# Sharing the weight low-part split between the vector engine and GpSimd for the QKV and output-projection units, with the pool bands built later and the tensor engine's attention loop reordered

A Trainium2 kernel in raw Bass, reviewed for correctness before it was run.

## The reference

~~~python
import math
import jax, jax.numpy as jnp
from jax import lax
import numpy as np
D_MODEL = 1024
BATCH = 1
SEQ = 256
DEPTH = 2
PLE_DIM = 256
N_MIXERS = 2
N_EVEN = (DEPTH + 1) // 2
N_ODD = DEPTH // 2
DH = 64
N_HEADS = D_MODEL // (2 * DH)
QK_WIDTH = N_HEADS * 2 * DH
V_WIDTH = N_HEADS * 2 * DH
QKV_WIDTH = 2 * QK_WIDTH + V_WIDTH
ATTN_SCALE = 1.0 / math.sqrt(DH)
ROPE_THETA = 10000.0
Q_BLOCK = 128
POOL_WINDOWS = (2, 4, 8, 16)
N_GROUPS = len(POOL_WINDOWS)
GROUP_W = D_MODEL // N_GROUPS
D_FF = 2816
N_EXPERTS = 8
TOP_K = 2
D_FF_EXPERT = 3584
RMS_EPS = 1e-6
kernel_name = "hybrid_diffattn_pool_moe_ple"
def rms_norm(x, g, eps=RMS_EPS):
    xf = x.astype(jnp.float32)
    y = xf * lax.rsqrt(jnp.mean(xf * xf, axis=-1, keepdims=True) + eps)
    return (y * g.astype(jnp.float32)).astype(x.dtype)
def rope_tables(seq, dim):
    inv = 1.0 / (ROPE_THETA ** (jnp.arange(0, dim, 2, dtype=jnp.float32) / dim))
    ang = jnp.arange(seq, dtype=jnp.float32)[:, None] * inv[None, :]
    return jnp.cos(ang), jnp.sin(ang)
def apply_rope(x, cos, sin):
    c = cos[None, :, None, None, :].astype(x.dtype)
    s = sin[None, :, None, None, :].astype(x.dtype)
    x1, x2 = jnp.split(x, 2, axis=-1)
    return jnp.concatenate([x1 * c - x2 * s, x2 * c + x1 * s], axis=-1)
def diff_attention(xn, w_qkv, w_o, q_norm, k_norm, lq1, lk1, lq2, lk2, subln_g, lam_init):
    B, S, _ = xn.shape
    qkv = xn @ w_qkv
    q, k, v = jnp.split(qkv, [QK_WIDTH, 2 * QK_WIDTH], axis=-1)
    q = q.reshape(B, S, N_HEADS, 2, DH)
    k = k.reshape(B, S, N_HEADS, 2, DH)
    v = v.reshape(B, S, N_HEADS, 2 * DH)
    cos, sin = rope_tables(S, DH)
    q = apply_rope(rms_norm(q, q_norm), cos, sin)
    k = apply_rope(rms_norm(k, k_norm), cos, sin)
    lam = (jnp.exp(jnp.sum(lq1.astype(jnp.float32) * lk1.astype(jnp.float32)))
           - jnp.exp(jnp.sum(lq2.astype(jnp.float32) * lk2.astype(jnp.float32)))
           + lam_init)
    outs = []
    for blk in range(S // Q_BLOCK):
        q0 = blk * Q_BLOCK
        q1 = q0 + Q_BLOCK
        qb = q[:, q0:q1]
        kb = k[:, :q1]
        vb = v[:, :q1]
        s = jnp.einsum('bqhcd,bkhcd->bhcqk', qb, kb).astype(jnp.float32) * ATTN_SCALE
        mask = jnp.arange(q1)[None, :] <= jnp.arange(q0, q1)[:, None]
        s = jnp.where(mask, s, -jnp.inf)
        a = jax.nn.softmax(s, axis=-1)
        a = a[:, :, 0] - lam * a[:, :, 1]
        outs.append(jnp.einsum('bhqk,bkhe->bqhe', a.astype(vb.dtype), vb))
    o = jnp.concatenate(outs, axis=1)
    o = rms_norm(o, subln_g) * (1.0 - lam_init)
    return o.reshape(B, S, V_WIDTH) @ w_o
def pool_mixer(xn, w_pool, b_pool, scale):
    B, S, D = xn.shape
    xg = xn.reshape(B, S, N_GROUPS, GROUP_W).astype(jnp.float32)
    csum = jnp.cumsum(xg, axis=1)
    t = jnp.arange(S)
    outs = []
    for g, w in enumerate(POOL_WINDOWS):
        cg = csum[:, :, g]
        prev = jnp.pad(cg, ((0, 0), (w, 0), (0, 0)))[:, :S]
        cnt = jnp.minimum(t + 1, w).astype(jnp.float32)[None, :, None]
        outs.append((cg - prev) / cnt - xg[:, :, g])
    y = jnp.stack(outs, axis=2).astype(xn.dtype)
    y = jnp.einsum('bsgc,gce->bsge', y, w_pool) + b_pool
    return y.reshape(B, S, D) * scale
def swiglu(xn, w_gate, w_up, w_down):
    return (jax.nn.silu(xn @ w_gate) * (xn @ w_up)) @ w_down
def moe_swiglu(xn, w_router, w_gate, w_up, w_down):
    logits = (xn @ w_router).astype(jnp.float32)
    top_v, top_i = lax.top_k(logits, TOP_K)
    top_w = jax.nn.softmax(top_v, axis=-1)
    gates = jnp.sum(jax.nn.one_hot(top_i, N_EXPERTS, dtype=jnp.float32) * top_w[..., None], axis=-2)
    out = jnp.zeros_like(xn)
    for e in range(N_EXPERTS):
        ye = swiglu(xn, w_gate[e], w_up[e], w_down[e])
        out = out + gates[..., e:e + 1].astype(xn.dtype) * ye
    return out
def setup_inputs(seed: int = 0) -> dict:
    key = jax.random.key(seed)
    ks = iter(jax.random.split(key, 40))
    f32 = jnp.float32
    def w(shape, fan_in):
        return jax.random.normal(next(ks), shape, f32) * (fan_in ** -0.5)
    def gain(shape):
        return 1.0 + 0.02 * jax.random.normal(next(ks), shape, f32)
    return {
        "x": jax.random.normal(next(ks), (BATCH, SEQ, D_MODEL), f32),
        "p": jax.random.normal(next(ks), (DEPTH, BATCH, SEQ, PLE_DIM), f32),
        "norm_mix": gain((DEPTH, D_MODEL)),
        "norm_ffn": gain((DEPTH, D_MODEL)),
        "norm_ple": gain((DEPTH, D_MODEL)),
        "attn_w_qkv": w((N_EVEN, D_MODEL, QKV_WIDTH), D_MODEL),
        "attn_w_o": w((N_EVEN, V_WIDTH, D_MODEL), V_WIDTH),
        "attn_q_norm": gain((N_EVEN, DH)),
        "attn_k_norm": gain((N_EVEN, DH)),
        "attn_lambda_q1": 0.1 * jax.random.normal(next(ks), (N_EVEN, DH), f32),
        "attn_lambda_k1": 0.1 * jax.random.normal(next(ks), (N_EVEN, DH), f32),
        "attn_lambda_q2": 0.1 * jax.random.normal(next(ks), (N_EVEN, DH), f32),
        "attn_lambda_k2": 0.1 * jax.random.normal(next(ks), (N_EVEN, DH), f32),
        "attn_subln": gain((N_EVEN, 2 * DH)),
        "pool_w": w((N_ODD, N_GROUPS, GROUP_W, GROUP_W), GROUP_W),
        "pool_b": 0.02 * jax.random.normal(next(ks), (N_ODD, N_GROUPS, GROUP_W), f32),
        "pool_scale": 1.0 + 0.1 * jax.random.normal(next(ks), (N_ODD, D_MODEL), f32),
        "ffn_w_gate": w((N_EVEN, D_MODEL, D_FF), D_MODEL),
        "ffn_w_up": w((N_EVEN, D_MODEL, D_FF), D_MODEL),
        "ffn_w_down": w((N_EVEN, D_FF, D_MODEL), D_FF),
        "moe_router": w((N_ODD, D_MODEL, N_EXPERTS), D_MODEL),
        "moe_w_gate": w((N_ODD, N_EXPERTS, D_MODEL, D_FF_EXPERT), D_MODEL),
        "moe_w_up": w((N_ODD, N_EXPERTS, D_MODEL, D_FF_EXPERT), D_MODEL),
        "moe_w_down": w((N_ODD, N_EXPERTS, D_FF_EXPERT, D_MODEL), D_FF_EXPERT),
        "ple_w_proj": w((DEPTH, PLE_DIM, D_MODEL), PLE_DIM),
        "ple_w_gate": w((DEPTH, D_MODEL, D_MODEL), D_MODEL),
    }
def reference(x, p, norm_mix, norm_ffn, norm_ple,
              attn_w_qkv, attn_w_o, attn_q_norm, attn_k_norm,
              attn_lambda_q1, attn_lambda_k1, attn_lambda_q2, attn_lambda_k2, attn_subln,
              pool_w, pool_b, pool_scale,
              ffn_w_gate, ffn_w_up, ffn_w_down,
              moe_router, moe_w_gate, moe_w_up, moe_w_down,
              ple_w_proj, ple_w_gate):
    h = x
    for i in range(DEPTH):
        j = i // 2
        xn = rms_norm(h, norm_mix[i])
        if i % N_MIXERS == 0:
            lam_init = 0.8 - 0.6 * math.exp(-0.3 * i)
            mix = diff_attention(xn, attn_w_qkv[j], attn_w_o[j], attn_q_norm[j], attn_k_norm[j],
                                 attn_lambda_q1[j], attn_lambda_k1[j],
                                 attn_lambda_q2[j], attn_lambda_k2[j], attn_subln[j], lam_init)
        else:
            mix = pool_mixer(xn, pool_w[j], pool_b[j], pool_scale[j])
        h = h + mix
        xn = rms_norm(h, norm_ffn[i])
        if i % 2 == 0:
            ff = swiglu(xn, ffn_w_gate[j], ffn_w_up[j], ffn_w_down[j])
        else:
            ff = moe_swiglu(xn, moe_router[j], moe_w_gate[j], moe_w_up[j], moe_w_down[j])
        h = h + ff
        gate = jax.nn.sigmoid(rms_norm(h, norm_ple[i]) @ ple_w_gate[i])
        h = h + gate * (p[i].astype(h.dtype) @ ple_w_proj[i])
    return h
_drawn_inputs = setup_inputs
def setup_inputs(seed=0):
    import zlib
    import numpy as np
    out = dict(_drawn_inputs(seed))
    spreads = {}
    factors = {'norm_ple': 200.0,
     'attn_q_norm': 2.793,
     'attn_lambda_q1': 2.957,
     'attn_lambda_k1': 6.682,
     'attn_subln': 3.013,
     'pool_b': 19.354,
     'norm_ffn': 3.566,
     'attn_lambda_k2': 3.128,
     'pool_scale': 3.483}
    for name, (base, spread) in spreads.items():
        noise = np.random.default_rng([zlib.crc32(name.encode()), seed]).standard_normal(out[name].shape)
        drawn = base * np.exp(spread * noise) if base else spread * noise
        out[name] = __import__('jax').numpy.asarray(drawn.astype(out[name].dtype))
    for name, factor in factors.items():
        out[name] = (out[name] * factor).astype(out[name].dtype)
    return out
~~~

## The kernel before

This version passed the check below.

Parts that the change does not touch are left out, as marked.

~~~python
from contextlib import ExitStack
import concourse.bass as bass
from concourse import mybir
F32 = mybir.dt.float32
F32R = mybir.dt.float32r
I32 = mybir.dt.int32
U32 = mybir.dt.uint32
ALU = mybir.AluOpType
ACT = mybir.ActivationFunctionType
AX_X = mybir.AxisListType.X
P = 128
SEQ = 256
TT = SEQ // P
D = 1024
KD = D // P
DH = 64
HEADS = D // (2 * DH)
SUB = 2 * HEADS
NE = 8
FF = 2816
FE = 3584
PLE = 256
EPS = 1e-6
LAM_INIT = 0.2
SCALE = DH ** -0.5
MASKED = -1e30
UNIT = 2048
RAW = 7
SPLIT = 3
AHEAD = 2
U_QKV = 0
U_WO = 12
U_FFN = 16
JF = FF // 256
U_PLE0 = U_FFN + 3 * JF
U_POOL = U_PLE0 + 5
U_MOE = U_POOL + 1
FB = FE // 512
PER_EXPERT = 6 * FB
U_TURN = U_MOE + PER_EXPERT - 2
SLOTS = P
def trunk(nc, dram):
    ctx = ExitStack()
    with ctx:
        def sb(name, shape, dt=F32):
            return ctx.enter_context(nc.sbuf_tensor(name, shape, dt))
        def sem(name):
            return ctx.enter_context(nc.semaphore(name))
# ... lines 49 to 99 left out
        ps = ctx.enter_context(nc.psum_tensor("ps", [P, 8, 512], F32))
# ... lines 101 to 110 left out
        lam_in = tmp[:, D + P:D + P + 4 * DH].rearrange("p (a d) -> p a d", a=4)
        lam_prod = tmp[:, D + P + 4 * DH:D + P + 6 * DH].rearrange("p (a d) -> p a d", a=2)
        band = tmp[:, 3 * 512:3 * 512 + SEQ]
        squares = tmp[:, 0:D]
        turned = [tmp[:, D:D + 512], tmp[:, D + 512:2 * D]]
        probs = tmp[:, 0:3 * 512].rearrange("p (b n) -> p b n", b=3)
        probs_t = tmp[:, 3 * 512:4 * 512].rearrange("p (b n) -> p b n", b=2)
        logits_t = tmp[0:NE, 0:SEQ]
        hidden = tmp[:, 0:512]
        silu = tmp[:, 512:1024]
        sig = [tmp[:, 1024:1536], tmp[:, 1536:2048]]
        landed = [sem(f"landed{i}") for i in range(RAW)]
        (hi_ready, lo_ready, unit_used,
         x_landed, p_landed, gain_landed0, gain_landed1, small_landed, scale_landed, bias_landed, consts_ready,
         dve_chain, pool_chain, tile0_used, counts_inverted, bands_ready,
         p_transposed, p_hi_ready, p_lo_ready,
         squares_ready, mean_ready, rstd_ready, xs_ready, xs_transposed, xt_hi_ready, xt_lo_ready,
         resid_ready, block_copied,
         rope_g_ready, qk_squares, qk_mean, qk_rstd, qk_normed, qk_half, qk_rotated, qk_transposed, qk_t_copied,
         lam_summed, lam_exp, lam_ready,
         first_scores, scores_ready, shift_ready, exp_ready, probs_ready, probs_transposed, probs_t_copied,
         av_ready, av_copied,
         o_squares, o_mean, o_rstd, o_normed, o_transposed, o_hi_ready, o_lo_ready,
         silu_ready, hidden_ready, hidden_transposed, ht_hi_ready, ht_lo_ready, sig_ready, projected,
         pooled, pool_hi, pool_lo,
         router_hi_ready, router_lo_ready, routed, logits_t_ready, logits_ready, gap_ready, gap_exp, mask_ready, counted, more_ready,
         rows_hi, rows_lo,
         pick_ready, gathered, xe_hi_ready, xe_lo_ready, pick_transposed, pick_t_copied,
         y_hi_ready, y_lo_ready, scattered, added, stored) = (sem(n) for n in """
         hi_ready lo_ready unit_used
         x_landed p_landed gain_landed0 gain_landed1 small_landed scale_landed bias_landed consts_ready
         dve_chain pool_chain tile0_used counts_inverted bands_ready
         p_transposed p_hi_ready p_lo_ready
         squares_ready mean_ready rstd_ready xs_ready xs_transposed xt_hi_ready xt_lo_ready
         resid_ready block_copied
         rope_g_ready qk_squares qk_mean qk_rstd qk_normed qk_half qk_rotated qk_transposed qk_t_copied
         lam_summed lam_exp lam_ready
         first_scores scores_ready shift_ready exp_ready probs_ready probs_transposed probs_t_copied
         av_ready av_copied
         o_squares o_mean o_rstd o_normed o_transposed o_hi_ready o_lo_ready
         silu_ready hidden_ready hidden_transposed ht_hi_ready ht_lo_ready sig_ready projected
         pooled pool_hi pool_lo
# ... lines 153 to 156 left out
        gain_landed = [gain_landed0, gain_landed1]
        def raw_slot(u):
            return raw[:, u % RAW, :]
        def load_wait(eng, u, k=0):
            eng.wait_ge(landed[u % RAW], 16 * (u // RAW + 1) + 16 * (PER_EXPERT // RAW) * k)
        def split_hi(u, k=0):
            load_wait(nc.scalar, u, k)
            if u >= SPLIT:
                nc.scalar.wait_ge(unit_used, u - SPLIT + 1 + PER_EXPERT * k)
            nc.scalar.activation(w_hi[:, u % SPLIT, :], raw_slot(u), ACT.Copy).then_inc(hi_ready, 1)
        def split_lo(u, k=0):
            nc.vector.wait_ge(hi_ready, u + 1 + PER_EXPERT * k)
            nc.vector.tensor_tensor(w_lo[:, u % SPLIT, :], raw_slot(u), w_hi[:, u % SPLIT, :].bitcast(F32),
                                    ALU.subtract).then_inc(lo_ready, 1)
        def load(eng, u, view, k=0):
            if u >= RAW:
                eng.wait_ge(lo_ready, u - RAW + 1 + PER_EXPERT * k)
            dst = raw_slot(u).rearrange("p (c n) -> p c n", c=view.shape[1])
            eng.dma_start(dst, view).then_inc(landed[u % RAW], 16)
        def product(out, x, w, first, last):
            nc.tensor.matmul(out, x[0], w[0], start=first, stop=False)
            nc.tensor.matmul(out, x[0], w[1], start=False, stop=False)
            return nc.tensor.matmul(out, x[1], w[0], start=False, stop=last)
        def weights(u, c, n0, n, width):
            at = c * width + n0
            return w_hi[:, u % SPLIT, at:at + n], w_lo[:, u % SPLIT, at:at + n]
        def acts(c, tt):
            at = c * SEQ + tt * P
            return a_hi[:, at:at + P], a_lo[:, at:at + P]
        block = ctx.enter_context(nc.Block())
        @block.sync
        def _(sp):
# ... lines 189 to 207 left out
            for j in range(JF):
                if j == 2:
                    sp.wait_ge(o_transposed, 4)
                    load_gain(1)
                    load_gain(2)
                    sp.dma_start(scale_bc, dram["pool_scale"][0].partition_broadcast(P)).then_inc(scale_landed, 16)
                    sp.dma_start(bias_row, dram["pool_b"][0].rearrange("g e -> (g e)").unsqueeze(0)).then_inc(bias_landed, 16)
                if j == 5:
                    load_gain(3)
# ... lines 217 to 223 left out
            u += 1
            def load_ple(layer, u, k=0):
                load(sp, u, chunks(dram["ple_w_proj"][layer], 0, 2, 0, D), k)
                for n in range(4):
# ... lines 228 to 264 left out
                sp.dma_start(out[:, tt, cols], resid[:, tt, cols]).then_inc(stored, 16)
            sp.wait_ge(stored, 64)
        def dense_group(j):
            return U_FFN if j == 0 else U_FFN - 1 + 3 * j
        def dense_down(j):
            return U_PLE0 - 1 if j == JF - 1 else dense_group(j + 1) + 2
        def turn_unit(t0, f):
            return U_TURN + PER_EXPERT * (t0 - 1) + 6 * f + (2 if t0 == 0 and f == 0 else 0)
        XT_OF = {0: 0, 1: 1, 2: 2, 4: 3, 5: 4}
        NORM_BANKS = {n: (3, 4, 5, 6) if n == 5 else (4, 5, 6, 7) for n in XT_OF}
        PROJ_BANKS = ((0, 1, 2, 3), (0, 1, 2, 7))
        GATE_BANKS = ((4, 5, 6, 7), (3, 4, 5, 6))
        BUFS = 3
        RESID_TILE = {1: (3, 4), 2: (2, 4), 3: (3, 4), 4: (2, 4)}
        xs_flat = xs[:, :, :].rearrange("p t n -> p (t n)")
        def quarter(a, tt, b):
            return a[:, :].rearrange("p (c s) -> p c s", c=KD)[:, 4 * b:4 * b + 4, tt * P:(tt + 1) * P]
        def bank4(bank):
            return ps[:, bank, :].rearrange("p (c s) -> p c s", c=4)
        def pool_half(y, a, g):
            return (y if g < 2 else a)[:, 512 * (g % 2):512 * (g % 2) + 512]
        HEAD_TILES = TT * HEADS
        def keys_of(i):
            return P * (i // HEADS + 1)
        @block.tensor
        def _(pe):
            def unit(u, k=0):
                pe.wait_ge(lo_ready, u + 1 + PER_EXPERT * k)
            def transpose_norm(n):
                k = XT_OF[n]
                for q in range(4):
                    tt, b = q // 2, q % 2
                    pe.wait_ge(xs_ready, 4 * n + q + 1)
                    for c in range(4):
                        last = nc.tensor.transpose(ps[:, NORM_BANKS[n][q], c * P:(c + 1) * P],
                                                   xs[:, tt, (4 * b + c) * P:(4 * b + c + 1) * P], ident[:, :])
                    last.then_inc(xs_transposed, 1)
            def block512(u, half, banks, k=0, norm=None, early=False):
                unit(u, k)
                for tt in range(TT):
# ... lines 305 to 309 left out
                    if early and tt == 0:
                        last.then_inc(tile0_used, 1)
                last.then_inc(unit_used, 1)
            def project(layer, tt, u):
                for half in range(2):
                    for c in range(2):
# ... lines 316 to 319 left out
                return last
            def gates(layer, u, k=0):
                for n in range(4):
                    half = n // 2
# ... lines 324 to 344 left out
            for s in range(2):
                pe.wait_ge(qk_rotated, 2 * (s + 1))
                pe.wait_ge(block_copied, 8)
                for pair in range(4):
# ... lines 349 to 355 left out
                    last.then_inc(qk_transposed, 1)
            def score(i, c):
                qt, h, nk = i // HEADS, i % HEADS, keys_of(i)
                at, rows = 256 * c, slice(DH * c, DH * c + DH)
                nc.tensor.matmul(ps[:, i % BUFS, at:at + nk], q_t[rows, h, qt * P:(qt + 1) * P],
                                 qkv[rows, 0:qt + 1, h * P:(h + 1) * P], start=True, stop=False)
                return nc.tensor.matmul(ps[:, i % BUFS, at + nk - P:at + nk], ident[:, :], causal[:, :],
                                        start=False, stop=True)
            pe.wait_ge(block_copied, 12)
            pe.wait_ge(qk_t_copied, 8)
            for i in range(HEAD_TILES + 6):
                if i < HEAD_TILES:
                    if i >= BUFS:
                        pe.wait_ge(exp_ready, 2 * (i - BUFS + 1))
                    score(i, 0).then_inc(first_scores, 1)
                if 2 <= i < HEAD_TILES + 2:
                    j = i - 2
                    pe.wait_ge(probs_ready, j + 1)
                    if j >= 2:
                        pe.wait_ge(probs_t_copied, j - 1)
                    for kc in range(keys_of(j) // P):
                        last = nc.tensor.transpose(ps[:, 4 + j % 2, kc * P:(kc + 1) * P],
                                                   probs[:, j % BUFS, kc * P:(kc + 1) * P], ident[:, :])
                    last.then_inc(probs_transposed, 1)
                if i < HEAD_TILES:
                    pe.wait_ge(first_scores, i + 1)
                    score(i, 1).then_inc(scores_ready, 1)
                if 3 <= i < HEAD_TILES + 3:
                    j = i - 3
                    h, nt = j % HEADS, keys_of(j) // P
                    pe.wait_ge(probs_t_copied, j + 1)
                    if j % 4 == 0 and j >= 8:
                        pe.wait_ge(o_squares, 4 * (j // 4 - 1))
                    at = (j % 4) * P
                    for kc in range(nt):
                        last = nc.tensor.matmul(ps[:, 6 + (j // 4) % 2, at:at + P],
                                                probs_t[:, j % 2, kc * P:(kc + 1) * P],
                                                qkv[:, kc, 2 * D + h * P:2 * D + (h + 1) * P],
                                                start=kc == 0, stop=kc == nt - 1)
                    last.then_inc(av_ready, 1)
                if i >= 9 and (i - 9) % 4 == 0:
                    m = (i - 9) // 4
                    pe.wait_ge(o_normed, m + 1)
                    if m:
                        pe.wait_ge(o_lo_ready, m)
                    tt = m // 2
                    for h in range(4 * (m % 2), 4 * (m % 2) + 4):
                        last = nc.tensor.transpose(ps[:, 3, (h % 4) * P:(h % 4 + 1) * P],
                                                   qkv[:, tt, D + h * P:D + (h + 1) * P], ident[:, :])
                    last.then_inc(o_transposed, 1)
            pe.wait_ge(o_lo_ready, 4)
            for n in range(4):
                half = n // 2
# ... lines 409 to 417 left out
            def dense_in(j):
                for n, freed in ((0, silu_ready), (1, hidden_ready)):
# ... lines 420 to 423 left out
                    for tt in range(TT):
                        for c in range(KD):
                            if j == 0 and n == 0 and c % 4 == 0:
                                pe.wait_ge(xt_lo_ready, 4 * XT_OF[1] + 2 * tt + c // 4 + 1)
                            last = product(ps[:, n, 256 * tt:256 * tt + 256], acts(c, tt), weights(u, c, 0, 256, 256),
                                           c == 0, c == KD - 1)
                    last.then_inc(unit_used, 1)
            def dense_out(j):
                u = dense_down(j)
                unit(u)
                pe.wait_ge(ht_lo_ready, j + 1)
                for tt in range(TT):
# ... lines 436 to 440 left out
                    if j == JF - 1 and tt == 0:
                        last.then_inc(tile0_used, 1)
                last.then_inc(unit_used, 1)
            transpose_norm(1)
            for j in range(JF):
# ... lines 446 to 452 left out
            project(0, 0, U_PLE0)
            project(0, 1, U_PLE0).then_inc(unit_used, 1)
            transpose_norm(2)
            gates(0, U_PLE0 + 1)
            pe.wait_ge(bias_landed, 16)
            pe.wait_ge(resid_ready, 12)
            for q in range(4):
                cols = slice(512 * (q % 2), 512 * (q % 2) + 512)
                nc.tensor.matmul(ps[:, q, :], ones[0:1, :], bias_row[:, cols], start=True, stop=False)
            pe.wait_ge(bands_ready, 1)
            pe.wait_ge(rows_lo, 4)
            for g in range(4):
# ... lines 465 to 547 left out
            def turn(t0, k=0):
                pe.wait_ge(xe_lo_ready, t0 + 1 + k)
                for f in range(FB):
                    u, g = turn_unit(t0, f), JF + FB * t0 + f
                    for n, freed in ((0, silu_ready), (1, hidden_ready)):
                        for half in range(2):
# ... lines 554 to 556 left out
                            for c in range(4):
                                at = (4 * half + c) * P
                                last = product(ps[:, n, :], (xe_hi[:, at:at + P], xe_lo[:, at:at + P]),
                                               weights(u, c, 0, 512, 512), half == 0 and c == 0, half == 1 and c == 3)
                            last.then_inc(unit_used, 1)
                            u += 1
                    if f == 1 and t0:
# ... lines 564 to 596 left out
            for q in range(4):
                scatter(q, 0, turns)
            project(1, 1, U_TURN + 2).then_inc(unit_used, 1)
            transpose_norm(5)
            gates(1, U_TURN + 3, turns)
        @block.scalar
        def _(act):
            def used(u, k=0):
                act.wait_ge(unit_used, u + 1 + PER_EXPERT * k)
            def square_norm(n, tiles=range(TT)):
                for tt in tiles:
# ... lines 608 to 613 left out
                    tt, b = q // 2, q % 2
                    act.wait_ge(xs_transposed, 4 * XT_OF[n] + q + 1)
                    nc.scalar.activation(quarter(a_hi, tt, b), bank4(NORM_BANKS[n][q]), ACT.Copy).then_inc(xt_hi_ready, 1)
            def sigmoids(layer, n, u, k=0):
                for tt in range(TT):
                    q = 2 * n + tt
                    if n == 1 and tt == 0:
                        act.wait_ge(tile0_used, 3 if layer == 0 else 5)
                    else:
                        used(u, k)
                    if q >= 2:
                        act.wait_ge(resid_ready, 8 * (layer + 1) + q - 1)
                    nc.scalar.activation(sig[tt], ps[:, GATE_BANKS[layer][q], :], ACT.Sigmoid).then_inc(sig_ready, 1)
            act.wait_ge(x_landed, 16)
            square_norm(0)
            split_hi(0)
            transposed_hi(0)
            split_hi(1)
            for u in range(U_QKV, U_WO):
                split_hi(u + AHEAD)
                if u % 2 == 0:
                    continue
                nb = u // 2
                used(u)
                for tt in range(TT):
                    nc.scalar.activation(qkv[:, tt, 512 * nb:512 * nb + 512], ps[:, 2 * (nb % 4) + tt, :],
                                         ACT.Copy).then_inc(block_copied, 1)
                if nb == 2:
                    for layer in range(2):
                        act.wait_ge(p_transposed, layer + 1)
                        nc.scalar.activation(p_t_hi[:, layer, :], ps[:, 6 + layer, :], ACT.Copy).then_inc(p_hi_ready, 1)
                    act.wait_ge(small_landed, 144)
                    nc.scalar.activation(router_hi[:, 0:KD * NE], router[:, :], ACT.Copy).then_inc(router_hi_ready, 1)
                    act.wait_ge(lam_summed, 1)
                    nc.scalar.activation(lam_sum[:, :], lam_sum[:, :], ACT.Exp).then_inc(lam_exp, 1)
                for m in ((0, 1) if nb == 2 else (2, 3) if nb == 3 else ()):
                    s, tt = m // 2, m % 2
                    act.wait_ge(block_copied, 4 * (s + 1))
                    if m:
                        act.wait_ge(qk_mean, m)
                    nc.scalar.activation(squares, qkv[:, tt, s * D:(s + 1) * D], ACT.Square).then_inc(qk_squares, 1)
            for n in range(8):
                s, pair = n // 4, n % 4
# ... lines 657 to 663 left out
            for i in range(HEAD_TILES + 7):
                if i < HEAD_TILES:
                    b, nk = i % BUFS, keys_of(i)
                    act.wait_ge(shift_ready, i + 1)
                    if i == 0:
                        act.wait_ge(qk_rotated, 4)
                    if i >= BUFS:
                        act.wait_ge(probs_transposed, i - BUFS + 1)
                    for c in range(2):
                        nc.scalar.activation(probs[:, b, 256 * c:256 * c + nk], ps[:, b, 256 * c:256 * c + nk], ACT.Exp,
                                             bias=smax[:, b, 2 + c:3 + c], scale=SCALE,
                                             accum_out=esum[:, b, c:c + 1]).then_inc(exp_ready, 1)
                if 2 <= i < HEAD_TILES + 2:
                    j = i - 2
                    act.wait_ge(probs_transposed, j + 1)
                    if j >= 2:
                        act.wait_ge(av_ready, j - 1)
                    nc.scalar.activation(probs_t[:, j % 2, 0:keys_of(j)], ps[:, 4 + j % 2, 0:keys_of(j)],
                                         ACT.Copy).then_inc(probs_t_copied, 1)
                if 6 <= i < HEAD_TILES + 3 and (i - 3) % 4 == 3:
                    m = (i - 3) // 4
                    act.wait_ge(av_ready, 4 * (m + 1))
                    at = D + 512 * (m % 2)
                    nc.scalar.activation(qkv[:, m // 2, at:at + 512], ps[:, 6 + m % 2, :], ACT.Copy).then_inc(av_copied, 1)
                    for h in range(4):
                        nc.scalar.activation(y_hi[:, h * P:(h + 1) * P], ps[:, 6 + m % 2, h * P:(h + 1) * P], ACT.Square,
                                             accum_out=mean_sq[:, 80 + 4 * m + h:81 + 4 * m + h]).then_inc(o_squares, 1)
                if i >= 10 and (i - 10) % 4 == 0:
                    m = (i - 10) // 4
                    act.wait_ge(o_transposed, m + 1)
                    nc.scalar.activation(quarter(a_hi, m // 2, m % 2), bank4(3), ACT.Copy,
                                         scale=sub_gain[:, 0:1]).then_inc(o_hi_ready, 1)
# ... lines 696 to 786 left out
        def _(dve):
# ... lines 788 to 794 left out
            def norm_rows(n):
# ... lines 796 to 799 left out
                for q in range(4):
# ... lines 801 to 804 left out
                    nc.vector.scalar_tensor_tensor(out=xs[:, tt, cols], in0=resid[:, tt, cols], scalar=rstd[:, tt:tt + 1],
                                                   in1=gain_bc[n % 2][:, cols], op0=ALU.mult,
                                                   op1=ALU.mult).then_inc(xs_ready, 1)
            def transposed_lo(n):
                for q in range(4):
                    tt, b = q // 2, q % 2
                    dve.wait_ge(xt_hi_ready, 4 * XT_OF[n] + q + 1)
                    nc.vector.tensor_tensor(quarter(a_lo, tt, b), bank4(NORM_BANKS[n][q]),
                                            quarter(a_hi, tt, b).bitcast(F32), ALU.subtract).then_inc(xt_lo_ready, 1)
            def mean_of(at, n, width):
                return nc.vector.tensor_scalar(mean_sq[:, at:at + n], mean_sq[:, at:at + n], 1.0 / width, EPS,
# ... lines 816 to 821 left out
            def small_inputs():
# ... lines 823 to 826 left out
                for s in range(2):
                    for n, (angle, half) in enumerate(((0, 0), (1, 1), (0, 1), (1, 0))):
                        gain = qk_gain[:, s, half * 32:half * 32 + 32].unsqueeze(1).to_broadcast([P, TT, 32])
                        last = nc.vector.tensor_tensor(rope_g[:, s, :, n, :], rope[:, :, angle, :], gain, ALU.mult)
                last.then_inc(rope_g_ready, 1)
                dve.wait_ge(consts_ready, 1)
                nc.vector.reciprocal(inv_count[:, :], inv_count[:, :]).then_inc(counts_inverted, 1)
                nc.vector.tensor_scalar(sub_gain[:, :], sub_gain[:, :], 1.0 - LAM_INIT, None, ALU.mult)
            def embeddings_lo():
                for layer in range(2):
                    dve.wait_ge(p_hi_ready, layer + 1)
                    nc.vector.tensor_tensor(p_t_lo[:, layer, :], ps[:, 6 + layer, :], p_t_hi[:, layer, :].bitcast(F32),
                                            ALU.subtract).then_inc(p_lo_ready, 1)
                dve.wait_ge(router_hi_ready, 1)
                nc.vector.tensor_tensor(router_lo[:, 0:KD * NE], router[:, :], router_hi[:, 0:KD * NE].bitcast(F32),
                                        ALU.subtract).then_inc(router_lo_ready, 1)
                dve.wait_ge(lam_exp, 1)
                then(nc.vector.tensor_tensor(neg_lam[:, :], lam_sum[:, 1:2], lam_sum[:, 0:1], ALU.subtract))
                then(nc.vector.tensor_scalar(neg_lam[:, :], neg_lam[:, :], LAM_INIT, None, ALU.subtract))
            def rotate(m):
                s, tt = m // 2, m % 2
                x = qkv[:, tt, s * D:(s + 1) * D].rearrange("p (g d) -> p g d", g=SUB)
# ... lines 849 to 853 left out
                then(nc.vector.tensor_reduce(mean_sq[:, at:at + SUB], squares.rearrange("p (g d) -> p g d", g=SUB),
                                             AX_X, ALU.add))
                mean_of(at, SUB, DH).then_inc(qk_mean, 1)
                dve.wait_ge(qk_rstd, m + 1)
                nc.vector.tensor_tensor(x, x, rstd[:, at:at + SUB].unsqueeze(2).to_broadcast([P, SUB, DH]),
                                        ALU.mult).then_inc(qk_normed, 1)
                dve.wait_ge(qk_normed, m + 1)
                t = turned[0].rearrange("p (g d) -> p g d", g=SUB)
                t2 = turned[1].rearrange("p (g d) -> p g d", g=SUB)
                then(nc.vector.tensor_tensor(t, x2, factor(1), ALU.mult))
                dve.wait_ge(qk_half, m + 1)
                nc.vector.tensor_tensor(x1, x1, factor(0), ALU.mult)
                then(nc.vector.tensor_tensor(x2, x2, factor(2), ALU.mult))
                nc.vector.tensor_tensor(x1, x1, t, ALU.subtract)
                nc.vector.tensor_tensor(x2, x2, t2, ALU.add).then_inc(qk_rotated, 1)
            for u in range(U_QKV, U_WO):
                split_lo(u + AHEAD)
                if u == 1:
                    small_inputs()
                if u == 5:
                    embeddings_lo()
                    rotate(0)
                if u == 6:
                    rotate(1)
                if u in (7, 9):
                    rotate(2 + (u - 7) // 2)
            def softmax_end(j):
                b, nk = j % BUFS, keys_of(j)
                dve.wait_ge(exp_ready, 2 * (j + 1))
                then(nc.vector.reciprocal(esum[:, b, 2:4], esum[:, b, 0:2]))
                then(nc.vector.tensor_tensor(esum[:, b, 3:4], esum[:, b, 3:4], neg_lam[:, :], ALU.mult))
                second = probs[:, b, 256:256 + nk]
                then(nc.vector.tensor_scalar(second, second, esum[:, b, 3:4], None, ALU.mult))
                nc.vector.scalar_tensor_tensor(out=probs[:, b, 0:nk], in0=probs[:, b, 0:nk], scalar=esum[:, b, 2:3],
                                               in1=second, op0=ALU.mult, op1=ALU.add).then_inc(probs_ready, 1)
            for i in range(HEAD_TILES + 7):
                if i < HEAD_TILES:
                    b, nk = i % BUFS, keys_of(i)
                    dve.wait_ge(scores_ready, i + 1)
                    then(nc.vector.tensor_reduce(smax[:, b, 0:2],
                                                 ps[:, b, :].rearrange("p (c n) -> p c n", c=2)[:, :, 0:nk],
                                                 AX_X, ALU.max))
                    nc.vector.tensor_scalar(smax[:, b, 2:4], smax[:, b, 0:2], -SCALE, None,
                                            ALU.mult).then_inc(shift_ready, 1)
                if 1 <= i < HEAD_TILES + 1:
                    softmax_end(i - 1)
                if i >= 7 and (i - 7) % 4 == 0 and (i - 7) // 4 < 4:
                    m = (i - 7) // 4
                    dve.wait_ge(o_squares, 4 * (m + 1))
                    mean_of(80 + 4 * m, 4, 2 * DH).then_inc(o_mean, 1)
                if i >= 8 and (i - 8) % 4 == 0 and (i - 8) // 4 < 4:
                    m = (i - 8) // 4
                    dve.wait_ge(o_rstd, m + 1)
                    at = D + 512 * (m % 2)
                    o = qkv[:, m // 2, at:at + 512].rearrange("p (h d) -> p h d", h=4)
                    scale = rstd[:, 80 + 4 * m:84 + 4 * m].unsqueeze(2).to_broadcast([P, 4, 2 * DH])
                    nc.vector.tensor_tensor(o, o, scale, ALU.mult).then_inc(o_normed, 1)
                if i >= 10 and (i - 10) % 4 == 0:
                    m = (i - 10) // 4
                    dve.wait_ge(o_hi_ready, m + 1)
                    nc.vector.scalar_tensor_tensor(out=quarter(a_lo, m // 2, m % 2), in0=bank4(3), scalar=sub_gain[:, 0:1],
                                                   in1=quarter(a_hi, m // 2, m % 2).bitcast(F32), op0=ALU.mult,
                                                   op1=ALU.subtract).then_inc(o_lo_ready, 1)
            for u in range(U_WO, U_FFN):
                split_lo(u + AHEAD)
# ... lines 919 to 927 left out
            def hiddens(g, u, k=0):
                used(u, k)
                dve.wait_ge(silu_ready, g + 1 + FB * k)
                if g:
                    dve.wait_ge(hidden_transposed, g + FB * k)
                nc.vector.tensor_tensor(hidden, silu, ps[:, 1, :], ALU.mult).then_inc(hidden_ready, 1)
            def hidden_lo(g, k=0):
                dve.wait_ge(ht_hi_ready, g + 1 + FB * k)
                nc.vector.tensor_tensor(h_t_lo[:, :], ps[:, 2, :], h_t_hi[:, :].bitcast(F32),
                                        ALU.subtract).then_inc(ht_lo_ready, 1)
            norm_rows(1)
            transposed_lo(1)
# ... lines 940 to 1104 left out
        def _(pool):
            chain = [0]
            def then(ins):
                chain[0] += 1
                ins.then_inc(pool_chain, 1)
                pool.wait_ge(pool_chain, chain[0])
            nc.gpsimd.memset(minus_half[:, :], -0.5)
            nc.gpsimd.memset(ones[:, :], 1.0)
# ... lines 1113 to 1124 left out
            nc.gpsimd.iota(iota_expert[:, :], pattern=[[1, NE]], base=0, channel_multiplier=0,
                           allow_small_or_imprecise_dtypes=True).then_inc(consts_ready, 1)
            pool.wait_ge(consts_ready, 1)
            def root(at, n):
                return nc.gpsimd.tensor_tensor(rstd[:, at:at + n], mean_sq[:, at:at + n], minus_half[:, 0:n], ALU.pow)
            def norm_root(n):
                for tt in range(TT):
                    pool.wait_ge(mean_ready, 2 * n + tt + 1)
                    root(tt, 1).then_inc(rstd_ready, 1)
            pool.dma_start(rope[:, :, :, :], dram["rope"].rearrange("(t p) a n -> p t a n", p=P)).then_inc(small_landed, 16)
            for n, name in enumerate(("attn_q_norm", "attn_k_norm")):
                pool.dma_start(qk_gain[:, n, :], dram[name][0].partition_broadcast(P)).then_inc(small_landed, 16)
            for n, name in enumerate(("attn_lambda_q1", "attn_lambda_k1", "attn_lambda_q2", "attn_lambda_k2")):
                pool.dma_start(lam_in[:, n, :], dram[name][0].partition_broadcast(P)).then_inc(small_landed, 16)
            pool.dma_start(router[:, :].rearrange("p (c e) -> p c e", c=KD),
                           dram["moe_router"][0].rearrange("(c p) e -> p c e", p=P)).then_inc(small_landed, 16)
            pool.dma_start(sub_gain[:, :], dram["attn_subln"].rearrange("a p -> p a"),
                           allow_slow_non_contiguous=True).then_inc(small_landed, 16)
            norm_root(0)
            for layer in range(2):
                pool.dma_start(p_sb[:, layer], dram["p"][layer, 0].rearrange("(t p) n -> p t n", p=P)).then_inc(p_landed, 16)
            nc.gpsimd.memset(router_hi[:, KD * NE:].bitcast(F32), 0.0)
            nc.gpsimd.memset(router_lo[:, KD * NE:].bitcast(F32), 0.0)
            pool.wait_ge(counts_inverted, 1)
            for g in range(4):
                w = 2 << g
                then(nc.gpsimd.memset(band, 1.0))
                then(nc.gpsimd.affine_select(out=band, in_=band, compare_op=ALU.is_ge, fill=0.0, base=0,
                                             pattern=[[1, SEQ]], channel_multiplier=-1))
                then(nc.gpsimd.affine_select(out=band, in_=band, compare_op=ALU.is_ge, fill=0.0, base=w - 1,
                                             pattern=[[-1, SEQ]], channel_multiplier=1))
                nc.gpsimd.tensor_tensor(band[:, 0:w], band[:, 0:w], inv_count[:, 0:w], ALU.mult)
                then(nc.gpsimd.tensor_scalar(band[:, w:SEQ], band[:, w:SEQ], 1.0 / w, None, ALU.mult))
                then(nc.gpsimd.tensor_tensor(band[:, 0:P], band[:, 0:P], ident[:, :], ALU.subtract))
                then(nc.gpsimd.tensor_copy(band_hi[:, g, :], band))
                nc.gpsimd.tensor_tensor(band_lo[:, g, :], band[:, 0:16], band_hi[:, g, 0:16].bitcast(F32), ALU.subtract)
                then(nc.gpsimd.tensor_copy(band_own[:, g, w:P], band[:, w:P]))
                then(nc.gpsimd.memset(band[:, 0:w], 1.0 / w))
                then(nc.gpsimd.affine_select(out=band[:, 0:w], in_=band[:, 0:w], compare_op=ALU.is_ge, fill=0.0, base=0,
                                             pattern=[[1, w]], channel_multiplier=-1))
                then(nc.gpsimd.tensor_tensor(band[:, 0:w], band[:, 0:w], ident[:, 0:w], ALU.subtract))
                then(nc.gpsimd.tensor_copy(band_own[:, g, 0:w], band[:, 0:w]))
            nc.gpsimd.nop().then_inc(bands_ready, 1)
            for m in range(4):
                s, tt = m // 2, m % 2
                pool.wait_ge(qk_mean, m + 1)
                root(16 + SUB * m, SUB).then_inc(qk_rstd, 1)
                pool.wait_ge(qk_normed, m + 1)
                if m == 0:
                    pool.wait_ge(rope_g_ready, 1)
                else:
                    pool.wait_ge(qk_rotated, m)
                x1 = qkv[:, tt, s * D:(s + 1) * D].rearrange("p (g d) -> p g d", g=SUB)[:, :, 0:32]
                nc.gpsimd.tensor_tensor(turned[1].rearrange("p (g d) -> p g d", g=SUB), x1,
                                        rope_g[:, s, tt, 3, :].unsqueeze(1).to_broadcast([P, SUB, 32]),
                                        ALU.mult).then_inc(qk_half, 1)
            for m in range(4):
                pool.wait_ge(o_mean, m + 1)
                root(80 + 4 * m, 4).then_inc(o_rstd, 1)
            norm_root(1)
            norm_root(2)
            norm_root(3)
            norm_root(4)
            for q in range(4):
                cols = slice(512 * q, 512 * q + 512)
                pool.wait_ge(rows_hi, 4 + q + 1)
                nc.gpsimd.tensor_tensor(a_lo[:, cols], xs_flat[:, cols], a_hi[:, cols].bitcast(F32),
                                        ALU.subtract).then_inc(rows_lo, 1)
            norm_root(5)
_INS = ["x", "p", "norm_mix", "norm_ffn", "norm_ple", "attn_w_qkv", "attn_w_o", "attn_q_norm", "attn_k_norm",
        "attn_lambda_q1", "attn_lambda_k1", "attn_lambda_q2", "attn_lambda_k2", "attn_subln", "pool_w", "pool_b",
        "pool_scale", "ffn_w_gate", "ffn_w_up", "ffn_w_down", "moe_router", "moe_w_gate", "moe_w_up", "moe_w_down",
        "ple_w_proj", "ple_w_gate"]
def kernel(**inputs):
# ... lines 1199 to 1208 left out
    for key, a in arrays.items():
        dram[key[3:-5]] = nc.dram_tensor(key, a.shape, mybir.dt.from_np(a.dtype), kind="ExternalInput").ap()
    dram["out"] = nc.dram_tensor("out_0_dram", (1, SEQ, D), F32, kind="ExternalOutput").ap()
# ... lines 1212 to 1215 left out
~~~

## The change

The residual half of each weight unit from 2 to 15 is to be computed in two column halves, one on the vector engine and one on GpSimd, so that the QKV and output projections wait less for `lo_ready`. To free GpSimd for this, the pooling bands are built after attention, with guards on their scratch area. The tensor engine's attention loop now issues the value product between the two score products and leaves the probability transposes for last, so that it waits less on the softmax.

~~~diff
--- before.py
+++ after.py
@@ -29,8 +29,9 @@
 SPLIT = 3
 AHEAD = 2
 U_QKV = 0
 U_WO = 12
+SHARED = range(2, 16)
 U_FFN = 16
 JF = FF // 256
 U_PLE0 = U_FFN + 3 * JF
 U_POOL = U_PLE0 + 5
@@ -119,9 +120,9 @@
         hidden = tmp[:, 0:512]
         silu = tmp[:, 512:1024]
         sig = [tmp[:, 1024:1536], tmp[:, 1536:2048]]
         landed = [sem(f"landed{i}") for i in range(RAW)]
-        (hi_ready, lo_ready, unit_used,
+        (hi_ready, lo_ready, shared_ready, unit_used,
          x_landed, p_landed, gain_landed0, gain_landed1, small_landed, scale_landed, bias_landed, consts_ready,
          dve_chain, pool_chain, tile0_used, counts_inverted, bands_ready,
          p_transposed, p_hi_ready, p_lo_ready,
          squares_ready, mean_ready, rstd_ready, xs_ready, xs_transposed, xt_hi_ready, xt_lo_ready,
@@ -136,9 +137,9 @@
          router_hi_ready, router_lo_ready, routed, logits_t_ready, logits_ready, gap_ready, gap_exp, mask_ready, counted, more_ready,
          rows_hi, rows_lo,
          pick_ready, gathered, xe_hi_ready, xe_lo_ready, pick_transposed, pick_t_copied,
          y_hi_ready, y_lo_ready, scattered, added, stored) = (sem(n) for n in """
-         hi_ready lo_ready unit_used
+         hi_ready lo_ready shared_ready unit_used
          x_landed p_landed gain_landed0 gain_landed1 small_landed scale_landed bias_landed consts_ready
          dve_chain pool_chain tile0_used counts_inverted bands_ready
          p_transposed p_hi_ready p_lo_ready
          squares_ready mean_ready rstd_ready xs_ready xs_transposed xt_hi_ready xt_lo_ready
@@ -165,13 +166,23 @@
                 nc.scalar.wait_ge(unit_used, u - SPLIT + 1 + PER_EXPERT * k)
             nc.scalar.activation(w_hi[:, u % SPLIT, :], raw_slot(u), ACT.Copy).then_inc(hi_ready, 1)
         def split_lo(u, k=0):
             nc.vector.wait_ge(hi_ready, u + 1 + PER_EXPERT * k)
-            nc.vector.tensor_tensor(w_lo[:, u % SPLIT, :], raw_slot(u), w_hi[:, u % SPLIT, :].bitcast(F32),
+            n = UNIT // 2 if u in SHARED else UNIT
+            nc.vector.tensor_tensor(w_lo[:, u % SPLIT, 0:n], raw_slot(u)[:, 0:n], w_hi[:, u % SPLIT, 0:n].bitcast(F32),
                                     ALU.subtract).then_inc(lo_ready, 1)
+        def share_lo(u):
+            nc.gpsimd.wait_ge(hi_ready, u + 1)
+            n = UNIT // 2
+            nc.gpsimd.tensor_tensor(w_lo[:, u % SPLIT, n:], raw_slot(u)[:, n:], w_hi[:, u % SPLIT, n:].bitcast(F32),
+                                    ALU.subtract).then_inc(shared_ready, 1)
+        def split_wait(eng, u, k=0):
+            eng.wait_ge(lo_ready, u + 1 + PER_EXPERT * k)
+            if u in SHARED:
+                eng.wait_ge(shared_ready, u - SHARED[0] + 1)
         def load(eng, u, view, k=0):
             if u >= RAW:
-                eng.wait_ge(lo_ready, u - RAW + 1 + PER_EXPERT * k)
+                split_wait(eng, u - RAW, k)
             dst = raw_slot(u).rearrange("p (c n) -> p c n", c=view.shape[1])
             eng.dma_start(dst, view).then_inc(landed[u % RAW], 16)
         def product(out, x, w, first, last):
             nc.tensor.matmul(out, x[0], w[0], start=first, stop=False)
@@ -273,8 +284,9 @@
         XT_OF = {0: 0, 1: 1, 2: 2, 4: 3, 5: 4}
         NORM_BANKS = {n: (3, 4, 5, 6) if n == 5 else (4, 5, 6, 7) for n in XT_OF}
         PROJ_BANKS = ((0, 1, 2, 3), (0, 1, 2, 7))
         GATE_BANKS = ((4, 5, 6, 7), (3, 4, 5, 6))
+        ROTATE_AT = (5, 6, 7, 9)
         BUFS = 3
         RESID_TILE = {1: (3, 4), 2: (2, 4), 3: (3, 4), 4: (2, 4)}
         xs_flat = xs[:, :, :].rearrange("p t n -> p (t n)")
         def quarter(a, tt, b):
@@ -288,9 +300,9 @@
             return P * (i // HEADS + 1)
         @block.tensor
         def _(pe):
             def unit(u, k=0):
-                pe.wait_ge(lo_ready, u + 1 + PER_EXPERT * k)
+                split_wait(pe, u, k)
             def transpose_norm(n):
                 k = XT_OF[n]
                 for q in range(4):
                     tt, b = q // 2, q % 2
@@ -367,20 +379,8 @@
                 if i < HEAD_TILES:
                     if i >= BUFS:
                         pe.wait_ge(exp_ready, 2 * (i - BUFS + 1))
                     score(i, 0).then_inc(first_scores, 1)
-                if 2 <= i < HEAD_TILES + 2:
-                    j = i - 2
-                    pe.wait_ge(probs_ready, j + 1)
-                    if j >= 2:
-                        pe.wait_ge(probs_t_copied, j - 1)
-                    for kc in range(keys_of(j) // P):
-                        last = nc.tensor.transpose(ps[:, 4 + j % 2, kc * P:(kc + 1) * P],
-                                                   probs[:, j % BUFS, kc * P:(kc + 1) * P], ident[:, :])
-                    last.then_inc(probs_transposed, 1)
-                if i < HEAD_TILES:
-                    pe.wait_ge(first_scores, i + 1)
-                    score(i, 1).then_inc(scores_ready, 1)
                 if 3 <= i < HEAD_TILES + 3:
                     j = i - 3
                     h, nt = j % HEADS, keys_of(j) // P
                     pe.wait_ge(probs_t_copied, j + 1)
@@ -392,8 +392,20 @@
                                                 probs_t[:, j % 2, kc * P:(kc + 1) * P],
                                                 qkv[:, kc, 2 * D + h * P:2 * D + (h + 1) * P],
                                                 start=kc == 0, stop=kc == nt - 1)
                     last.then_inc(av_ready, 1)
+                if i < HEAD_TILES:
+                    pe.wait_ge(first_scores, i + 1)
+                    score(i, 1).then_inc(scores_ready, 1)
+                if 2 <= i < HEAD_TILES + 2:
+                    j = i - 2
+                    pe.wait_ge(probs_ready, j + 1)
+                    if j >= 2:
+                        pe.wait_ge(probs_t_copied, j - 1)
+                    for kc in range(keys_of(j) // P):
+                        last = nc.tensor.transpose(ps[:, 4 + j % 2, kc * P:(kc + 1) * P],
+                                                   probs[:, j % BUFS, kc * P:(kc + 1) * P], ident[:, :])
+                    last.then_inc(probs_transposed, 1)
                 if i >= 9 and (i - 9) % 4 == 0:
                     m = (i - 9) // 4
                     pe.wait_ge(o_normed, m + 1)
                     if m:
@@ -622,8 +634,10 @@
                     else:
                         used(u, k)
                     if q >= 2:
                         act.wait_ge(resid_ready, 8 * (layer + 1) + q - 1)
+                    if layer == 0 and q == 0:
+                        act.wait_ge(bands_ready, 1)
                     nc.scalar.activation(sig[tt], ps[:, GATE_BANKS[layer][q], :], ACT.Sigmoid).then_inc(sig_ready, 1)
             act.wait_ge(x_landed, 16)
             square_norm(0)
             split_hi(0)
@@ -871,13 +885,10 @@
                 if u == 1:
                     small_inputs()
                 if u == 5:
                     embeddings_lo()
-                    rotate(0)
-                if u == 6:
-                    rotate(1)
-                if u in (7, 9):
-                    rotate(2 + (u - 7) // 2)
+                if u in ROTATE_AT:
+                    rotate(ROTATE_AT.index(u))
             def softmax_end(j):
                 b, nk = j % BUFS, keys_of(j)
                 dve.wait_ge(exp_ready, 2 * (j + 1))
                 then(nc.vector.reciprocal(esum[:, b, 2:4], esum[:, b, 0:2]))
@@ -1144,9 +1155,35 @@
             for layer in range(2):
                 pool.dma_start(p_sb[:, layer], dram["p"][layer, 0].rearrange("(t p) n -> p t n", p=P)).then_inc(p_landed, 16)
             nc.gpsimd.memset(router_hi[:, KD * NE:].bitcast(F32), 0.0)
             nc.gpsimd.memset(router_lo[:, KD * NE:].bitcast(F32), 0.0)
+            def rotate_half(m):
+                s, tt = m // 2, m % 2
+                pool.wait_ge(qk_mean, m + 1)
+                root(16 + SUB * m, SUB).then_inc(qk_rstd, 1)
+                pool.wait_ge(qk_normed, m + 1)
+                if m == 0:
+                    pool.wait_ge(rope_g_ready, 1)
+                else:
+                    pool.wait_ge(qk_rotated, m)
+                x1 = qkv[:, tt, s * D:(s + 1) * D].rearrange("p (g d) -> p g d", g=SUB)[:, :, 0:32]
+                nc.gpsimd.tensor_tensor(turned[1].rearrange("p (g d) -> p g d", g=SUB), x1,
+                                        rope_g[:, s, tt, 3, :].unsqueeze(1).to_broadcast([P, SUB, 32]),
+                                        ALU.mult).then_inc(qk_half, 1)
+            for u in range(U_QKV, U_WO):
+                if u + AHEAD in SHARED:
+                    share_lo(u + AHEAD)
+                if u in ROTATE_AT:
+                    rotate_half(ROTATE_AT.index(u))
+            for m in range(4):
+                pool.wait_ge(o_mean, m + 1)
+                root(80 + 4 * m, 4).then_inc(o_rstd, 1)
+            for u in range(U_WO, U_FFN):
+                if u + AHEAD in SHARED:
+                    share_lo(u + AHEAD)
+            norm_root(1)
             pool.wait_ge(counts_inverted, 1)
+            pool.wait_ge(o_transposed, 4)
             for g in range(4):
                 w = 2 << g
                 then(nc.gpsimd.memset(band, 1.0))
                 then(nc.gpsimd.affine_select(out=band, in_=band, compare_op=ALU.is_ge, fill=0.0, base=0,
@@ -1164,25 +1201,8 @@
                                              pattern=[[1, w]], channel_multiplier=-1))
                 then(nc.gpsimd.tensor_tensor(band[:, 0:w], band[:, 0:w], ident[:, 0:w], ALU.subtract))
                 then(nc.gpsimd.tensor_copy(band_own[:, g, 0:w], band[:, 0:w]))
             nc.gpsimd.nop().then_inc(bands_ready, 1)
-            for m in range(4):
-                s, tt = m // 2, m % 2
-                pool.wait_ge(qk_mean, m + 1)
-                root(16 + SUB * m, SUB).then_inc(qk_rstd, 1)
-                pool.wait_ge(qk_normed, m + 1)
-                if m == 0:
-                    pool.wait_ge(rope_g_ready, 1)
-                else:
-                    pool.wait_ge(qk_rotated, m)
-                x1 = qkv[:, tt, s * D:(s + 1) * D].rearrange("p (g d) -> p g d", g=SUB)[:, :, 0:32]
-                nc.gpsimd.tensor_tensor(turned[1].rearrange("p (g d) -> p g d", g=SUB), x1,
-                                        rope_g[:, s, tt, 3, :].unsqueeze(1).to_broadcast([P, SUB, 32]),
-                                        ALU.mult).then_inc(qk_half, 1)
-            for m in range(4):
-                pool.wait_ge(o_mean, m + 1)
-                root(80 + 4 * m, 4).then_inc(o_rstd, 1)
-            norm_root(1)
             norm_root(2)
             norm_root(3)
             norm_root(4)
             for q in range(4):
~~~

## The check

The check is the build for the chip, then a run in the instruction-level simulator with its race detector on. The run must end, and the outputs must be finite and agree with the reference within bounds. The ways it can end:

A. it passes
B. a data race: two accesses to the same memory (SBUF, PSUM or DRAM) that nothing orders, a PSUM bank conflict among them
C. a semaphore race: a wait that different increments can meet, or an increment or clear that is not ordered with a wait and can change what the wait sees
D. deadlock or hang: instructions wait on each other for ever, whether the build finds the cycle, the simulator stops, or the run times out
E. NaN or inf turns up in an output or on the way
F. wrong values: finite, but they differ from the reference by more than the check allows
G. a read of memory that was never written or still holds another tile's data, or an access out of bounds
H. the build refuses the kernel: no space, an operand or instruction that the hardware rules do not allow, or a check of the builder such as low-precision accumulation
I. the chip stops the program with an error

## The review, before the run

**Weight slots, the largest change.** For units 2 to 15 the vector engine writes columns 0:1024 of `w_lo[:, u % SPLIT]` and GpSimd writes 1024:2048.
- Readers: `unit` now calls `split_wait`, which needs `lo_ready >= u+1` and `shared_ready >= u-1`. GpSimd's increments run 2, 3, …, 15 in order, so unit u is increment u-1. Unit 12 needs 11 and unit 15 needs 14, and 14 is the total.
- Reuse of `w_hi` and `w_lo`: `split_hi(u)` waits for `unit_used` of unit u-3, and the tensor engine used that unit only after both halves were done. GpSimd enters through `hi_ready`, so it inherits this order. The crossings at unit 3 (after a full vector write) and unit 16 (after a GpSimd half) are covered the same way.
- Reuse of `raw`: `load` calls `split_wait(eng, u - RAW, k)`, so unit 9 waits for unit 2's GpSimd half and unit 22 for unit 15's. Expert units lie at 55 and above, and u-7 stays outside `SHARED`.
- The dtype pattern matches the existing GpSimd subtraction into `a_lo`. No PSUM operand is involved.

**GpSimd order against deadlock.**
- At u=5, `share_lo(7)` needs `hi_ready >= 8`, which the scalar engine gives at the start of its own u=5. `rotate_half(0)` then needs `qk_mean` from the vector engine's `rotate(0)`, at the same u.
- At u=6, 7 and 9 both sides use `ROTATE_AT`, and each split precedes its rotation on both engines.
- `share_lo(13)` completes before attention, so the `o_mean` roots are reachable.
- `share_lo(15)` needs unit 12 used, which follows those roots. No cycle appears.

**Band scratch, the least trusted place.** `band` is `tmp[:, 1536:1792]`, inside `turned[1]`, `probs_t` and `sig[1]`.
- Earlier accesses: `pool.wait_ge(o_transposed, 4)` follows the last value product (i=18; the fourth transpose group is at i=21). The tensor engine has also waited for `probs_t_copied` and all four `qk_rotated`.
- Later accesses: `act.wait_ge(bands_ready, 1)` precedes the first layer-0 sigmoid. `hidden`, `silu` and `squares` stay below column 1024 during the dense FFN.
- `inv_count` is now read late. It is indexed as an SBUF tensor of its own, not as a view of `tmp`.
- The remaining doubt is an alias among the omitted definitions. Band outputs already had to survive attention in the old order, so a new clash there is unlikely.
- The scalar wait cannot cycle. The bands need nothing later than `norm_root(1)`, and the layer-0 gates already need `norm_root(2)`, which follows the bands.

**Attention loop.**
- At trip i the value product j=i-3 needs `probs_t_copied >= i-2`, made at scalar trip i-1. That copy needs the exponentials of i-1 (scores from tensor trip i-1) and transposes j=i-3, also from tensor trip i-1.
- Transposes j=i-2 need `probs_ready >= i-1`, made at vector trip i-1.
- At i=11 and i=15 the `o_squares` waits of 4 and 8 are met by scalar trips 6 and 10. At i=17, `o_normed >= 3` comes from vector trip 16, which needs nothing past tensor trip 17's transposes.
- Banks 0–2, 4–5 and 6–7 keep their guards: `exp_ready`, `probs_t_copied`, `o_squares`.
- By the Trainium skill's PSUM page, a `start` clears written-bits across its bank. Each group still closes before the next opens in that bank, and value products use other banks than scores.

**Semaphores and numerics.** The name tuple and the string list agree. `shared_ready` has one writer engine, in order, and one more semaphore fits the 256 in the skill's overview. Each column gets the same fp32 subtraction as before.

Chances: A 88%, B 5%, C 1%, D 2%, E 0.5%, F 1%, G 0.5%, H 1.5%, I 0.5%.

Forecast: A

## The result

The version passed the check.

## Which parts matter

Each of these was run through the same check:

- the change without its part at lines 371 to 396 (from `if 2 <= i < HEAD_TILES + 2:`) of the kernel before: passed the check
- the change without its part at lines 1148 to 1184 (from `pool.wait_ge(counts_inverted, 1)`) of the kernel before: deadlocked ("DeadlockException: Deadlock detected! / simulate(): machine quiescent with 52 timeline(s) still parked — deadlock: /   core 0 I-1052: parked on DeviceAcquire { device: Engine { engine: PE, component: WAIT_STAGE }, role: OTHER, parts: DeviceParts { mask: 65535, mode: 0 } }")

## Why

**The shared split is counted right.** GpSimd calls `share_lo` for units 2 to 13 in its first loop and for 14 and 15 in its second, so `shared_ready` ends at 14. A reader of unit u waits for `u - SHARED[0] + 1`, which is 1 for unit 2 and 14 for unit 15. Only GpSimd raises this semaphore, in unit order, so each value stands for one unit. Had the wait kept the form `u + 1`, unit 14 would have asked for 15, which never comes (not run).

**Both halves are guarded when a slot is used again.** `w_lo` is overwritten only after `hi_ready`, which the scalar engine raises after waiting for `unit_used` of the unit three earlier. `load` goes through `split_wait(eng, u - RAW, k)`, so unit 9 cannot land on unit 2's raw data before GpSimd has read its columns. A `load` still waiting on `lo_ready` alone would, as far as the printed lines show, leave GpSimd's read unordered with the DMA (not run).

**The run without the GpSimd part deadlocked, and the code shows why.**
- In that version `split_wait` still asks for `shared_ready`, and `share_lo` is defined but never called. The tensor engine uses units 0 and 1, then stops at unit 2, waiting for a first increment.
- On the scalar engine, `split_hi(5)` at u=3 needs `unit_used >= 3`, which needs unit 2.
- On the vector engine, `split_lo(5)` at u=3 therefore stops too, before `rotate(0)` at u=5.
- GpSimd, in its old order, builds the bands and then waits for `qk_mean`, which `rotate(0)` would have given.

The tool text names one instruction parked for the PE `WAIT_STAGE`. That fits, but it does not print the semaphore.

**The band scratch is ordered by position as well as by waits.** `band` overlaps `turned[1]`, `probs_t` and `sig[1]`. The new `pool.wait_ge(o_transposed, 4)` covers the last reads of `probs_t`.

GpSimd has passed an earlier wait that also covers them. For m=3, `pool.wait_ge(o_mean, m + 1)` follows 16 `o_squares` increments, and the last of those follow `act.wait_ge(av_ready, 4 * (m + 1))`, which is 16. Dropping the `o_transposed` wait alone should leave those reads ordered (not run).

On the other side, `act.wait_ge(bands_ready, 1)` stands before the first layer-0 sigmoid. The bands sit above `norm_root(2)`. Placing them below `norm_root(3)` would make that wait a cycle, because norm 3 needs the layer-0 gates that the scalar engine would be holding back (not run).

**The attention reorder is safe but is not needed for the pass.** The version without it also passed. In the new order the value product stands between the two score products but writes banks 6 and 7, while scores use banks 0 to 2. The first score group is closed by its `stop=True`. The transposes keep their `probs_ready` and `probs_t_copied` waits, and each value product still needs only transposes from an earlier trip.

**Not settled.** No run removed the `o_transposed` wait, the `bands_ready` wait or the `shared_ready` test in `load` singly. Several waits stand in lines left out, and no timing is shown.

## On a chip

The pass leaves open whether the sharing gains time. The Trainium skill's SBUF page says that a Vector instruction with two SBUF inputs contends with a GpSimd instruction that reads SBUF, the later one blocking; both halves of the split are two-input subtractions over SBUF. No chip run or timing is shown.

## The review in hindsight

The forecast was right. The deciding step was the count: "unit u is increment u-1. Unit 12 needs 11 and unit 15 needs 14, and 14 is the total", together with walking GpSimd's new order against `hi_ready` and `qk_mean`. The deadlock without the GpSimd part fits this, since `share_lo` is the only source of `shared_ready`, but it does not test the count itself.

One argument was right but could have gone further. The review rested the earlier uses of the band scratch on `pool.wait_ge(o_transposed, 4)` and called this the place of least trust. GpSimd's own loop over `o_mean`, earlier in program order, already places every read of `probs_t` before the bands. Following that chain would have shown the new wait to be a second guard on those reads. It does not touch the doubt the review kept, an alias among the omitted definitions.

## What to carry to other kernels

When the work that frees a buffer or completes an operand is split over two engines, check that every consumer and every reuse waits for both halves, and that each wait on the new semaphore names the right increment and none asks for more than its total. The waits and the calls that satisfy them must arrive together: here, taking out the producing part alone deadlocked the kernel. When scratch work moves within an engine's program, list the waits that engine has already passed and those that other engines make on it, since they bear on both the races and the cycles.
